# A change to a kernel

A Trainium2 kernel in raw Bass. Each change is traced through the code before it is run; then its result is given, and at the end why.

## The inputs

From the reference program:

~~~python
D_MODEL = 1024
BATCH = 1
SEQ = 2048
DEPTH = 1
CHUNK = 64
SSD_EXPAND = 2
SSD_INNER = SSD_EXPAND * D_MODEL
SSD_HEADDIM = 64
SSD_HEADS = SSD_INNER // SSD_HEADDIM
SSD_GROUPS = 4
SSD_STATE = 128
SSD_CONV = 4
SSD_CONV_DIM = SSD_INNER + 2 * SSD_GROUPS * SSD_STATE
DT_MIN = 0.001
DT_MAX = 0.1
SC_WIDTH = D_MODEL
SC_CONV = 3
N_BRANCHES = 2
_S0 = SSD_INNER
_S1 = _S0 + SSD_CONV_DIM
_S2 = _S1 + SSD_HEADS
_S3 = _S2 + SC_WIDTH
_S4 = _S3 + SC_WIDTH
_S5 = _S4 + SC_WIDTH
IN_DIM = _S5 + N_BRANCHES * D_MODEL
IN_SPLITS = (_S0, _S1, _S2, _S3, _S4, _S5)
N_EXPERTS = 32
TOP_K = 4
EXPERT_FF = D_MODEL
SWIGLU_LIMIT = 7.0
SWIGLU_ALPHA = 1.702
DN_ALPHA = (2.0 * DEPTH) ** 0.25
DN_BETA = (8.0 * DEPTH) ** -0.25
LN_EPS = 1e-5
RMS_EPS = 1e-5
N_ADA = 6
kernel_name = 'hybrid_ssd_shortconv_moe_deepnorm'
_drawn_inputs = setup_inputs
def setup_inputs(seed: int = 0) -> dict:
    key = jax.random.key(seed)
    ks = jax.random.split(key, 26)
    L, D = DEPTH, D_MODEL
    def nrm(k, shape, scale):
        return jax.random.normal(k, shape, jnp.float32) * scale
    dt0 = jnp.exp(jax.random.uniform(ks[7], (L, SSD_HEADS), jnp.float32,
                                     minval=math.log(DT_MIN), maxval=math.log(DT_MAX)))
    return {
        'x': nrm(ks[0], (BATCH, SEQ, D), 1.0),
        'c': nrm(ks[1], (BATCH, D), 1.0),
        'w_ada': nrm(ks[2], (L, D, N_ADA * D), D ** -0.5),
        'b_ada': nrm(ks[3], (L, N_ADA * D), 0.02),
        'w_in': nrm(ks[4], (L, D, IN_DIM), D ** -0.5),
        'conv_ssd_w': nrm(ks[5], (L, SSD_CONV, SSD_CONV_DIM), SSD_CONV ** -0.5),
        'conv_ssd_b': nrm(ks[6], (L, SSD_CONV_DIM), 0.02),
        'dt_bias': dt0 + jnp.log(-jnp.expm1(-dt0)),
        'a_log': jnp.log(jax.random.uniform(ks[8], (L, SSD_HEADS), jnp.float32, minval=1.0, maxval=16.0)),
        'd_skip': 1.0 + nrm(ks[9], (L, SSD_HEADS), 0.02),
        'ssd_norm_w': 1.0 + nrm(ks[10], (L, SSD_INNER), 0.02),
        'w_ssd_out': nrm(ks[11], (L, SSD_INNER, D), DN_BETA * SSD_INNER ** -0.5),
        'conv_short_w': nrm(ks[12], (L, SC_CONV, SC_WIDTH), SC_CONV ** -0.5),
        'w_short_out': nrm(ks[13], (L, SC_WIDTH, D), DN_BETA * SC_WIDTH ** -0.5),
        'b_gate': nrm(ks[14], (L, N_BRANCHES * D), 0.02),
        'w_o': nrm(ks[15], (L, D, D), DN_BETA * D ** -0.5),
        'ln1_g': 1.0 + nrm(ks[16], (L, D), 0.02),
        'ln1_b': nrm(ks[17], (L, D), 0.02),
        'w_router': nrm(ks[18], (L, D, N_EXPERTS), D ** -0.5),
        'b_router': nrm(ks[19], (L, N_EXPERTS), 0.01),
        'w_gu': nrm(ks[20], (L, N_EXPERTS, D, 2 * EXPERT_FF), D ** -0.5),
        'b_gu': nrm(ks[21], (L, N_EXPERTS, 2 * EXPERT_FF), 0.02),
        'w_down': nrm(ks[22], (L, N_EXPERTS, EXPERT_FF, D), DN_BETA * EXPERT_FF ** -0.5),
        'b_down': nrm(ks[23], (L, N_EXPERTS, D), 0.02),
        'ln2_g': 1.0 + nrm(ks[24], (L, D), 0.02),
        'ln2_b': nrm(ks[25], (L, D), 0.02),
    }
def setup_inputs(seed=0):
    import zlib
    import numpy as np
    out = dict(_drawn_inputs(seed))
    spreads = {}
    factors = {'conv_ssd_b': 8.0,
     'd_skip': 25.625,
     'ssd_norm_w': 24.592,
     'b_gate': 8.0,
     'b_router': 4.356,
     'b_gu': 8.0,
     'b_down': 8.0,
     'ln2_g': 8.285,
     'ln2_b': 8.033}
    for name, (base, spread) in spreads.items():
        noise = np.random.default_rng([zlib.crc32(name.encode()), seed]).standard_normal(out[name].shape)
        drawn = base * np.exp(spread * noise) if base else spread * noise
        out[name] = __import__('jax').numpy.asarray(drawn.astype(out[name].dtype))
    for name, factor in factors.items():
        out[name] = (out[name] * factor).astype(out[name].dtype)
    return out
~~~

## The kernel

This version passes the check below. Parts that the changes do not touch are left out, as marked.

~~~python
import math
from contextlib import ExitStack
import concourse.bass as bass
from concourse import mybir
F32 = mybir.dt.float32
F32R = mybir.dt.float32r
I32 = mybir.dt.int32
F16 = mybir.dt.float16
U32 = mybir.dt.uint32
ALU = mybir.AluOpType
ACT = mybir.ActivationFunctionType
AX = mybir.AxisListType
P = 128
D = 1024
SEQ = 2048
KD = D // P
TT = SEQ // P
INNER = 2 * D
HEADS = 32
HD = 64
# ... lines 21 to 25 left out
EXPERTS = 32
TOPK = 4
# ... lines 28 to 33 left out
BANK = 512
# ... lines 35 to 42 left out
ROW_Q = ROW_Z + N_Z
ROW_GATE = ROW_Q + N_SC
N_ROWS = ROW_GATE + N_GATE
MOE_TILES = SEQ * TOPK // P + EXPERTS
# ... lines 47 to 55 left out
def wait(eng, sem, value):
    if isinstance(value, int) and value <= 0:
        return
    eng.wait_ge(sem, value)
def apart(eng, S):
    eng.sem_inc(S.passed, 1)
# ... lines 62 to 85 left out
        self.eng, self.sem, self.n, self.k = eng, sem, 0, 0
# ... lines 87 to 94 left out
def stack(ctx, nc, phase):
    def sb(name, shape, dt=F32):
        return ctx.enter_context(nc.sbuf_tensor(f"{phase}_{name}", shape, dt))
    def ps(name, shape, dt=F32):
        return ctx.enter_context(nc.psum_tensor(f"{phase}_ps_{name}", shape, dt))
# ... lines 100 to 106 left out
class Rows:
    GROUP = 4
# ... lines 109 to 111 left out
    PARTS = 2 * KD
    def __init__(self, ctx, nc, S, sem):
        sb, ps = stack(ctx, nc, "mod")
        self.bias = [sb(f"bias{g}", [P, BANK]) for g in range(2)]
        self.heads = S.heads
        self.dt_hi, self.dt_lo = (sb(f"dt_{n}", [P, KD, HEADS], F32R) for n in ("hi", "lo"))
        self.psR = ps("row", [P, BANK])
# ... lines 119 to 133 left out
def steps_of(pe, M, h_hi, h_lo, cols, ks=range(KD)):
# ... lines 135 to 140 left out
def project_bank(pe, S, w_hi, w_lo, h_hi, h_lo, b, ks=range(KD)):
    cols = slice(b * BANK, (b + 1) * BANK)
# ... lines 143 to 146 left out
def front(nc, A, S, sem, sems, M, h_hi, h_lo):
    with ExitStack() as ctx:
        sb, ps = stack(ctx, nc, "nin")
        R = 4
        GROUP = 4
# ... lines 152 to 155 left out
        PARTS = M.PARTS
# ... lines 157 to 169 left out
        KH = KD // 2
# ... lines 171 to 177 left out
        halves, stats, sqrt_done, inverse, normed, transposed, modulated, rounded, split = (
            sem(f"nin_{n}") for n in ("halves", "stats", "sqrt", "inverse", "normed", "transposed", "modulated", "rounded", "split"))
# ... lines 180 to 267 left out
                def turn(t):
                    pe.wait_ge(normed, t + 1)
                    for half in range(2):
                        wait(pe, modulated, 2 * t + half - 1)
                        for k in range(KH):
                            m = half * KH + k
                            last = pe.transpose(psT[half][:, k, :], xt[t % R][:, m * P:(m + 1) * P], S.ident[:])
                        last.then_inc(transposed, 1)
# ... lines 276 to 403 left out
        sb, ps = stack(ctx, nc, "dec")
# ... lines 405 to 497 left out
        sb, _ = stack(ctx, nc, "prj")
        TB = SEQ // BANK
# ... lines 500 to 520 left out
        S.yo, S.late = S.kept("y", [P, 2, BANK]), S.kept("late", [P, 3, BANK])
# ... lines 522 to 524 left out
        sb, ps = stack(ctx, nc, "prj")
        TB = SEQ // BANK
# ... lines 527 to 533 left out
        stored = sems("prj_stored", 2)
# ... lines 535 to 711 left out
def scan_tiles(nc, A, S, sem, sems, h_hi, h_lo, w_hi, w_lo, gb, w_split, done, load_w, round_w, split_w):
    with ExitStack() as ctx:
        sb, ps = stack(ctx, nc, "ssd")
        GT = HG * HD // P
        UNITS = GROUPS * TT
        TB = SEQ // BANK
        BANKS = N_LATE * TB
        STEPS = 3 * KD
# ... lines 720 to 1011 left out
def branches(nc, A, S, sem, sems):
    with ExitStack() as ctx:
        sb, ps = stack(ctx, nc, "brn")
        KY, KQ = INNER // P, KD
        ITEMS = KY + KQ
        NU = D // P
        TB = SEQ // BANK
        NRAW, NSQ = 8, 4
        SECOND = 16
# ... lines 1021 to 1027 stand in the diff
        w = S.brn_w
        w_hi = [sb(f"w_hi{i}", [P, ITEMS, P], F32R) for i in range(2)]
        w_lo = [sb(f"w_lo{i}", [P, ITEMS, P], F32R) for i in range(2)]
        gates = [S.yo, S.late[:, 0:2, :]]
        ta, stored = S.ta, S.mixin_out
        tb_ = [sb(f"tb{i}", [P, BANK]) for i in range(2)]
        nw = sb("norm_w", [P, KY])
        psA = [ps(f"a{i}", [P, BANK]) for i in range(2)]
# ... lines 1036 to 1042 stand in the diff
                "part_a", "part_b", "scaled", "combined", "gates_on"))
        def middle(eng, tb, fn):
            with eng.Fori(1, NU // 2 - 1) as r:
                for s in range(2):
                    fn(r * 2 + (tb * NU + s), r * 2 + s, s)
# ... lines 1048 to 1050 left out
        with nc.Block() as block:
            @block.sync
            def _(sp):
# ... lines 1054 to 1068 left out
                def load_items(tb, items):
                    for j in items:
                        i = tb * ITEMS + j
                        src = S.y_d[j * P:(j + 1) * P] if j < KY else S.rows_d[(ROW_Q + j - KY) * P:(ROW_Q + j - KY + 1) * P]
                        if i >= NRAW:
                            sp.wait_ge(low, i - NRAW + 1)
                            if (i - NRAW) % ITEMS < KY:
                                squares = (i - NRAW) // ITEMS * KY + (i - NRAW) % ITEMS + 1
# ... lines 1077 to 1079 left out
                for tb in range(TB):
# ... lines 1081 to 1095 left out
                    if tb + 1 < TB:
                        load_items(tb + 1, range(NRAW))
                    load(tb * NU + NU - 1, NU - 1, 1, tb)
                sp.wait_ge(low, TB * ITEMS)
                apart(sp, S)
                sp.wait_ge(squared, TB * KY)
# ... lines 1102 to 1120 stand in the diff
                    middle(pool, tb, lambda u, n, s: store(u, n, s, tb))
# ... lines 1122 to 1127 stand in the diff
                    wait(act, unit_done, u - 1)
                    for c in range(W3):
                        act.wait_ge(w_in[c], 16 * u + 16)
                        act.copy(w_hi[s][:, c * KD:(c + 1) * KD, :], w[c][:]).then_inc(w_rounded, 1)
# ... lines 1132 to 1145 stand in the diff
                            round_w(tb * NU + 1, 1, 1)
                        if j < KY:
                            act.activation(hi[:, j, :], raw[j % NRAW], ACT.Identity, scale=nw[:, j:j + 1]).then_inc(rounded, 1)
                            wait(act, summed, tb * KY + j - NSQ + 1)
                            act.activation(sq[j % NSQ], raw[j % NRAW], ACT.Square).then_inc(squared, 1)
# ... lines 1151 to 1155 left out
                    wait(act, combined, tb * NU)
                    act.activation(rstd, psQ[:], ACT.Sqrt, bias=S.eps[:], scale=1.0 / INNER).then_inc(root_done, 1)
                    for s in range(2):
                        open_gates(tb * NU + s, s, s)
                    middle(act, tb, weights_and_gates)
# ... lines 1161 to 1169 stand in the diff
                    for c in range(W3):
                        part = slice(c * KD, (c + 1) * KD)
                        dve.wait_ge(w_rounded, W3 * u + c + 1)
                        dve.tensor_tensor(w_lo[s][:, part, :], w[c][:], w_hi[s][:, part, :].bitcast(F32), ALU.subtract).then_inc(w_split, 1)
# ... lines 1174 to 1180 stand in the diff
                    dve.tensor_tensor(ta[s][:], ta[s][:], gates[s][:, 0, :], ALU.mult).then_inc(scaled, 1)
# ... lines 1182 to 1187 stand in the diff
                    if j == 0:
                        wait(dve, ss_done, tb)
                        dve.tensor_copy(sqs[:], sq[0]).then_inc(summed, 1)
                    else:
                        dve.wait_ge(summed, i)
                        dve.tensor_tensor(sqs[:], sqs[:], sq[j % NSQ], ALU.add).then_inc(summed, 1)
                def items(tb, js):
                    for j in js:
                        dve.wait_ge(rounded, tb * ITEMS + j + 1)
                        if j < KY:
                            dve.scalar_tensor_tensor(out=lo[:, j, :], in0=raw[j % NRAW], scalar=nw[:, j:j + 1],
                                                     in1=hi[:, j, :].bitcast(F32), op0=ALU.mult, op1=ALU.subtract).then_inc(low, 1)
                        else:
                            dve.tensor_tensor(lo[:, j, :], raw[j % NRAW], hi[:, j, :].bitcast(F32), ALU.subtract).then_inc(low, 1)
                        if 0 < j <= KY:
                            add_square(tb, j - 1)
# ... lines 1204 to 1213 stand in the diff
                    dve.wait_ge(rstd_ready, tb + 1)
                    with dve.Fori(0, NU // 2 - 1) as r:
# ... lines 1216 to 1223 stand in the diff
                    wait(pe, combined, u - 1)
                    for k in range(ITEMS):
# ... lines 1226 to 1249 left out
def mix_out(nc, A, S, sem, sems):
    with ExitStack() as ctx:
        sb, ps = stack(ctx, nc, "mix")
# ... lines 1253 to 1256 left out
        g1, sh2, sc2 = sb("g1", [P, D]), sb("sh2", [P, D]), sb("sc2", [P, D])
        wo = S.wo
# ... lines 1259 to 1265 stand in the diff
            return [sb(f"{name}{i}", shape, dt) for i in range(R)]
        wr = sb("w_router", [P, KD, EXPERTS])
        br = sb("b_router", [P, EXPERTS])
# ... lines 1269 to 1271 left out
        hT = [wo[i][:].rearrange("p (k t) -> p k t", k=KD) for i in range(2)]
        psM = [ps(f"m{i}", [P, D]) for i in range(2)]
# ... lines 1274 to 1279 stand in the diff
        strict, ones = sb("strict", [P, P], F16), sb("ones", [P, P], F16)
        past = [sb(f"past{i}", [P, EXPERTS], F16) for i in range(C)]
        ranks = sb("ranks", [P, TOPK, EXPERTS])
        par_in, wo_rounded, wo_split = (sem(f"mix_{n}") for n in ("params", "wo_rounded", "wo_split"))
# ... lines 1284 to 1295 stand in the diff
            def _(sp):
                def load_wo(k):
# ... lines 1298 to 1307 stand in the diff
                    sp.dma_start(xt[t % R][:], A["x"][t * P:(t + 1) * P, :]).then_inc(x_in[t % R], 16)
# ... lines 1309 to 1312 left out
                sp.dma_start(wr[:], A["w_router_t"].rearrange("p (k n) -> p k n", k=KD)).then_inc(par_in, 16)
                for dst, name in ((lg, "ln1_g"), (lb, "ln1_b"), (br, "b_router")):
                    sp.dma_start(dst[:], A[name][0].partition_broadcast(P)).then_inc(par_in, 16)
                for dst, i in ((sc2, ADA_SC2), (sh2, ADA_SH2)):
# ... lines 1317 to 1332 stand in the diff
                pool.wait_ge(made, 3)
                pool.affine_select(out=strict[:], in_=ones[:], pattern=[[1, P]], compare_op=ALU.is_gt, fill=0.0,
                                   base=0, channel_multiplier=-1).then_inc(made, 1)
                def store(t):
                    s = t % R
                    pool.wait_ge(x1_ready, t + 1)
                    apart(pool, S)
                    pool.dma_start(S.x1_d[t * P:(t + 1) * P, :], x1[s][:]).then_inc(x1_out[s], 16)
                    pool.wait_ge(h_ready, t + 1)
# ... lines 1342 to 1378 stand in the diff
            @block.tensor
            def _(pe):
# ... lines 1381 to 1401 stand in the diff
                    for half in range(2):
                        wait(pe, h_kept, 2 * (t - 1) + half + 1)
                        for k in range(KH):
# ... lines 1405 to 1419 stand in the diff
                        pe.wait_ge(made, 4)
                    pe.wait_ge(choice, CHOICE * q + 5)
                    wait(pe, weighed, q)
                    pe.matmul(psR[:, cols], strict[:], S.chosen[:, q, :], start=True, stop=False)
                    pe.matmul(psR[:, cols], ones[:], past[q % C][:], start=False, stop=True).then_inc(ranked, 1)
                def count():
                    pe.wait_ge(logits, TT)
                    pe.matmul(psL[:, EXPERTS:2 * EXPERTS], ones[:], past[(TT - 1) % C][:], start=True, stop=False)
                    pe.wait_ge(choice, CHOICE * (TT - 1) + 5)
                    pe.matmul(psL[:, EXPERTS:2 * EXPERTS], ones[:], S.chosen[:, TT - 1, :], start=False, stop=True).then_inc(counted, 1)
# ... lines 1430 to 1436 stand in the diff
                        rank(t - 4)
# ... lines 1438 to 1452 stand in the diff
                        dve.wait_ge(par_in, 112)
                    dve.wait_ge(x_in[s], 16 * (t // R + 1))
                    parts = 1 if t < TT - 1 else 2
                    for part in range(parts):
                        cols = slice(part * D // parts, (part + 1) * D // parts)
                        dve.wait_ge(mixed, 2 * t + part + 3 - parts)
# ... lines 1459 to 1462 left out
                def first_moments(t):
                    s = t % R
                    for half in range(2):
                        dve.wait_ge(summed, t + 1 + (half if t == TT - 1 else 0))
                        dve.bn_stats(st[s][:, half, :], r[:, half * BANK:(half + 1) * BANK]).then_inc(halves, 1)
                def first_centre(t):
                    s = t % R
                    dve.wait_ge(halves, 2 * (t + 1))
                    apart(dve, S)
                    dve.bn_aggr(mv[s][:], st[s][:]).then_inc(stats, 1)
                    dve.wait_ge(stats, t + 1)
                    dve.scalar_tensor_tensor(out=r[:], in0=r[:], scalar=mv[s][:, 0:1], in1=lg[:], op0=ALU.subtract,
                                             op1=ALU.mult).then_inc(centred1, 1)
                def first_scale(t):
                    s = t % R
                    dve.wait_ge(root1, t + 1)
                    dve.reciprocal(rs[s][:], sd[s][:]).then_inc(inv1, 1)
                    dve.wait_ge(inv1, t + 1)
                    dve.wait_ge(centred1, t + 1)
                    wait(dve, x1_out[s], 16 * (t // R))
                    dve.scalar_tensor_tensor(out=x1[s][:], in0=r[:], scalar=rs[s][:], in1=lb[:], op0=ALU.mult,
                                             op1=ALU.add).then_inc(x1_ready, 1)
                def second_moments(t):
                    s = t % R
                    dve.wait_ge(x1_ready, t + 1)
                    for half in range(2):
                        dve.bn_stats(st2[s][:, half, :], x1[s][:, half * BANK:(half + 1) * BANK]).then_inc(halves2, 1)
                def second_centre(t):
                    s = t % R
                    dve.wait_ge(halves2, 2 * (t + 1))
                    apart(dve, S)
                    dve.bn_aggr(mv2[s][:], st2[s][:]).then_inc(stats2, 1)
                    dve.wait_ge(stats2, t + 1)
                    wait(dve, h_out[s], 16 * (t // R))
                    wait(dve, turned, 2 * (t - R + 1))
                    dve.scalar_tensor_tensor(out=xn[s][:], in0=x1[s][:], scalar=mv2[s][:, 0:1], in1=sc2[:], op0=ALU.subtract,
                                             op1=ALU.mult).then_inc(centred2, 1)
                def second_scale(t):
                    s = t % R
                    dve.wait_ge(root2, t + 1)
                    dve.reciprocal(rs2[s][:], sd2[s][:]).then_inc(inv2, 1)
                    dve.wait_ge(inv2, t + 1)
                    dve.wait_ge(centred2, t + 1)
                    dve.scalar_tensor_tensor(out=xn[s][:], in0=xn[s][:], scalar=rs2[s][:], in1=sh2[:], op0=ALU.mult,
                                             op1=ALU.add).then_inc(h_ready, 1)
# ... lines 1508 to 1516 left out
                def which_f(t):
                    dve.wait_ge(choice, CHOICE * t + 2)
                    dve.tensor_copy(idxf[:], idx[:, 0:TOPK]).then_inc(choice, 1)
                def flags(t):
                    if t == 0:
                        dve.wait_ge(made, 4)
                    dve.wait_ge(choice, CHOICE * t + 3)
                    dve.tensor_tensor(S.hot[:, t, :, :], idxf[:].unsqueeze(2).to_broadcast([P, TOPK, EXPERTS]),
                                      iota_e[:].unsqueeze(1).to_broadcast([P, TOPK, EXPERTS]), ALU.is_equal).then_inc(choice, 1)
                def choose(t):
                    dve.wait_ge(choice, CHOICE * t + 4)
                    with nc.allow_low_precision("counts up to 4"):
                        dve.tensor_reduce(S.chosen[:, t, :], S.hot[:, t, :, :].rearrange("p k e -> p e k"), AX.X, ALU.add).then_inc(choice, 1)
                def add_past(t):
                    dve.wait_ge(choice, CHOICE * t + 5)
                    wait(dve, ranked, t - C + 2)
                    dve.tensor_tensor(past[(t + 1) % C][:], past[t % C][:], S.chosen[:, t, :], ALU.add).then_inc(choice, 1)
                def weigh(t):
                    dve.wait_ge(ranked, t + 1)
                    dve.wait_ge(choice, CHOICE * t + 4)
                    wait(dve, rank_kept, t)
                    dve.tensor_tensor(ranks[:], S.hot[:, t, :, :], psR[:, t * EXPERTS:(t + 1) * EXPERTS].unsqueeze(1).to_broadcast(
                        [P, TOPK, EXPERTS]), ALU.mult).then_inc(weighed, 1)
# ... lines 1540 to 1579 stand in the diff
                        dve.wait_ge(counted, 1)
                        dve.tensor_copy(S.count[:], psL[:, EXPERTS:2 * EXPERTS]).then_inc(counted, 1)
                    if ranks_of:
                        weigh(t - 4)
                        keep_rank(t - 4)
                dve.wait_ge(rank_kept, TT)
                dve.wait_ge(counted, 2)
def route(nc, A, S, sem, sems):
    with ExitStack() as ctx:
        sb, ps = stack(ctx, nc, "rt")
        E = EXPERTS
# ... lines 1591 to 1752 left out
        sb, ps = stack(ctx, nc, "moe")
# ... lines 1754 to 1768 left out
        rows = sb("rows", [P, D])
        tok_i = sb("tok_i", [P, 1], I32)
        psG = ps("gu", [P, F2])
# ... lines 1772 to 1776 left out
        x_in, stored, homed = sem("moe_x"), sem("moe_stored"), sem("moe_homed")
# ... lines 1778 to 2057 left out
def combine(nc, A, S, sem, sems, out):
    with ExitStack() as ctx:
        sb, ps = stack(ctx, nc, "fin")
        R = 6
        Y = 4
        B = 4
# ... lines 2064 to 2079 left out
        g2_in, ln_in, bdn_in, alpha_ready, bdn_gated, copied, bdn_high, bdn_ready, turned, dense_high, dense_ready, taken, gated, added, \
            halves, stats, root, inverse, normed, ready = (sem(f"fin_{n}") for n in (
                "g2", "ln", "b_dn", "alpha", "b_dn_gated", "copied", "b_dn_high", "b_dn_ready", "turned", "dense_high", "dense_ready",
                "taken", "gated", "added", "halves", "stats", "root", "inverse", "normed", "ready"))
        row_in, stored = sems("fin_rows", R), sems("fin_stored", Y)
        with nc.Block() as block:
# ... lines 2086 to 2107 left out
            def _(pe):
# ... lines 2109 to 2113 left out
                for t in range(TT):
# ... lines 2115 to 2118 left out
                    for c in range(D // BANK):
                        cols = slice(c * BANK, (c + 1) * BANK)
                        pe.matmul(psB[t % B][:, cols], alpha[:], S.rows_of(t)[:, cols], start=True, stop=False)
                    pe.wait_ge(gated, t + 1)
                    for c in range(D // BANK):
                        cols = slice(c * BANK, (c + 1) * BANK)
# ... lines 2125 to 2129 left out
                    for c in range(D // BANK):
                        cols = slice(c * BANK, (c + 1) * BANK)
# ... lines 2132 to 2197 left out
def build(nc, A, out):
    with ExitStack() as top:
        in_use = []
        def sem(name):
            in_use.append(nc.alloc_semaphore(name=name))
            return in_use[-1]
# ... lines 2204 to 2207 left out
        def sems(name, n):
            return [sem(f"{name}{i}") for i in range(n)]
        def dram(name, shape, dt=F32):
            return nc.dram_tensor(name, shape, dt).ap()
        S = Shared()
        S.passed = nc.alloc_semaphore(name="passed")
        S.ada_d = dram("ada_scratch", (1, 4 * D))
# ... lines 2215 to 2221 stand in the diff
        S.sum_d = dram("sum_scratch", (SEQ + P, D))
        S.dense_d = dram("dense_scratch", (SEQ * EXPERTS, 1))
        sb, _ = stack(top, nc, "keep")
        S.ident = sb("ident", [P, P])
        S.tri = sb("tri", [P, P])
        S.ones = sb("ones", [P, P])
        S.eps = sb("eps", [P, 1])
        S.bank_stores, S.y_stores = N_LATE * SEQ // BANK // 3, GROUPS * TT // 2
        S.y_out, S.bank_out, S.brn_w_in = ([nc.alloc_semaphore(name=f"{name}{i}") for i in range(n)]
                                           for name, n in (("y_out", 2), ("bank_out", 3), ("brn_w", 3)))
# ... lines 2232 to 2235 left out
        S.prj_w = kept("w0", [P, KD, P])
        S.brn_w, S.w0 = [S.prj_w], []
# ... lines 2238 to 2240 left out
        S.w_hi0, S.w_lo0 = S.w0
        with ExitStack() as ctx:
# ... lines 2243 to 2249 left out
            with ExitStack() as hctx:
                sb, _ = stack(hctx, nc, "h")
                h_hi = sb("hi", [P, KD, SEQ], F32R)
                h_lo = sb("lo", [P, KD, SEQ], F32R)
# ... lines 2254 to 2257 left out
                _, ps = stack(first_psum, nc, "prj")
# ... lines 2259 to 2271 left out
        sb, _ = stack(top, nc, "keep")
        S.probs = sb("probs", [P, TT * TOPK])
        S.logits = sb("logits", [P, TT * EXPERTS])
        S.dense = S.logits
        S.slot_token = sb("slot_token", [P, MOE_COLS], I32)
        S.slot_home = sb("slot_home", [P, MOE_COLS], I32)
        S.slot_prob = sb("slot_prob", [P, MOE_COLS], I32)
        S.expert = sb("expert", [P, MOE_COLS], I32)
        S.fresh = sb("fresh", [P, MOE_COLS], I32)
# ... lines 2281 to 2290 stand in the diff
            def routed(name, shape, dt=F32):
                return routing.enter_context(nc.sbuf_tensor(f"route_{name}", shape, dt, side="right"))
            S.hot, S.chosen = routed("hot", [P, TT, TOPK, EXPERTS], F16), routed("chosen", [P, TT, EXPERTS], F16)
            S.top, S.rank, S.count = routed("top", [P, TT, 8]), routed("rank", [P, TT * TOPK]), routed("count", [P, EXPERTS])
            mix_out(nc, A, S, sem, sems)
        S.spent = in_use[:]
        in_use.clear()
        sb, _ = stack(top, nc, "keep")
        S.w_gu = [sb(f"w_gu{c}", [P, D * 2 * FF // GU_ROWS]) for c in range(GU_ROWS // P)]
        S.gu_in, S.x1_in = sems("gu_in", len(S.w_gu)), sems("x1_in", len(S.w_gu))
        S.dense_out = sem("dense_out")
        S.rows_of = lambda t: S.w_gu[t // 4][:, t % 4 * D:(t % 4 + 1) * D]
# ... lines 2303 to 2308 left out
def layouts(i):
# ... lines 2310 to 2319 left out
    def col_tiles(w, width=P):
        rows, n = w.shape
# ... lines 2322 to 2368 left out
~~~

## The check

Each version is built for the chip and then run in the instruction-level simulator with its race detector on. The run must end, and the outputs must be finite and agree with the reference within bounds. A version can fail by a data race, a semaphore race, a deadlock, NaN or inf, wrong values, a read of memory that it has not written, or a refusal by the build. The simulator fills memory that was never written with NaN and refuses most reads of bytes that still belong to an earlier tile. The race detector takes semaphore waits and drains, with what follows from them, as order. Queue order serves between TensorE's matmuls and transposes, except in the row-tile case below; on another engine it does not order a compute instruction's write after an earlier compute instruction's read, whatever the distance. It also counts as data races, when nothing orders them, two engines on one PSUM bank and 32-partition quadrant, reads included; two matmuls from different row tiles of one tiling mode into one bank and quadrant; and two Pool instructions in which different Q7 cores both read or both write the same 16 partitions, the cores being counted from each operand's start partition. A wait on an engine's compute instruction covers its earlier compute instructions. Most reads of SBUF or PSUM bytes last written under another tensor's name are refused, padding included.

## Change 1, to the kernel above

~~~diff
--- before.py
+++ after.py
@@ -1021,7 +1021,7 @@
         raw = [S.wo[i // 2][:, i % 2 * BANK:(i % 2 + 1) * BANK] for i in range(NRAW)]
         hi = sb("hi", [P, ITEMS, BANK], F32R)
         lo = sb("lo", [P, ITEMS, BANK], F32R)
-        sq = [S.m[i // 2][:, i % 2 * BANK // P:(i % 2 + 1) * BANK // P, :].rearrange("p k t -> p (k t)") for i in range(NSQ)]
+        sq = [S.squares[i // 2][:, i % 2 * BANK // P:(i % 2 + 1) * BANK // P, :].rearrange("p k t -> p (k t)") for i in range(NSQ)]
         sqs = sb("sq_sum", [P, BANK])
         rstd = S.late[:, 2, :]
         W3 = ITEMS // KD
@@ -1036,7 +1036,7 @@
         psB = [ps(f"b{i}", [P, BANK]) for i in range(2)]
         psQ = ps("squares", [P, BANK])
         raw_in, w_in, gates_in = sems("brn_raw", NRAW), S.brn_w_in, sems("brn_gates", 2)
-        squared = sem("brn_squared")
+        squared, out_rounded, out_split = sem("brn_squared"), sem("brn_out_rounded"), sem("brn_out_split")
         nw_in, rounded, low, summed, w_rounded, w_split, item_used, unit_done, ss_done, root_done, rstd_ready, part_a, \
             part_b, scaled, combined, gates_on = (sem(f"brn_{n}") for n in (
                 "nw", "rounded", "low", "summed", "w_rounded", "w_split", "item_used", "unit", "ss", "root", "rstd",
@@ -1102,19 +1102,13 @@
                 apart(sp, S)
                 for k, dst in enumerate(S.wo):
                     sp.dma_start(dst[:], A["w_o"][k * P:(k + 1) * P, :]).then_inc(S.wo_in[k], 16)
-                sp.wait_ge(summed, TB * KY)
-                apart(sp, S)
-                for s in range(2):
-                    sp.wait_ge(stored[s], 16 * NU // 2)
-                    apart(sp, S)
-                for t, dst in enumerate(S.m):
-                    sp.dma_start(dst[:], S.mixin_d[:, t * P:(t + 1) * P].rearrange("(k p) t -> p k t", p=P)).then_inc(S.m_in[t], 16)
             @block.gpsimd
             def _(pool):
                 def store(u, n, s, tb):
-                    pool.wait_ge(combined, u + 1)
+                    pool.wait_ge(out_split, u + 1)
                     apart(pool, S)
-                    pool.dma_start(S.mixin_d[bass.ds(n * P, P), tb * BANK:(tb + 1) * BANK], ta[s][:]).then_inc(stored[s], 16)
+                    for part, src in zip(S.mixin_d, (tb_[s], ta[s])):
+                        pool.dma_start(part[bass.ds(n * P, P), tb * BANK:(tb + 1) * BANK], src[:]).then_inc(stored[s], 16)
                 for tb in range(TB):
                     for s in range(2):
                         store(tb * NU + s, s, s, tb)
@@ -1122,6 +1116,13 @@
                     if tb + 1 < TB:
                         store(tb * NU + NU - 2, NU - 2, 0, tb)
                         store(tb * NU + NU - 1, NU - 1, 1, tb)
+                pool.wait_ge(summed, TB * KY)
+                apart(pool, S)
+                for s in range(2):
+                    pool.wait_ge(stored[s], 32 * NU // 2)
+                    apart(pool, S)
+                for dst, part in zip(S.m, S.mixin_d):
+                    pool.dma_start(dst[:], part[:, 0:P].rearrange("(k p) t -> p k t", p=P).bitcast(F32R)).then_inc(S.m_in[0], 16)
             @block.scalar
             def _(act):
                 def round_w(u, n, s):
@@ -1132,14 +1133,22 @@
                 def open_gates(u, n, s):
                     act.wait_ge(gates_in[s], 16 * (u - s) + 32)
                     act.activation(gates[s][:], gates[s][:], ACT.Sigmoid).then_inc(gates_on, 1)
+                def round_out(u, s):
+                    act.wait_ge(combined, u + 1)
+                    act.copy(tb_[s][:].bitcast(F32R), ta[s][:]).then_inc(out_rounded, 1)
                 def weights_and_gates(u, n, s):
                     round_w(u, n, s)
                     open_gates(u, n, s)
+                    round_out(u - 2, s)
                 act.wait_ge(nw_in, 16)
                 for tb in range(TB):
                     round_w(tb * NU, 0, 0)
+                    if tb:
+                        round_out(tb * NU - 2, 0)
                     for j in range(ITEMS):
                         i = tb * ITEMS + j
+                        if tb and j == SECOND + 4:
+                            round_out(tb * NU - 1, 1)
                         act.wait_ge(raw_in[j % NRAW], 16 * (i // NRAW + 1))
                         wait(act, item_used, (tb - 1) * ITEMS + j + 1 if tb else 0)
                         if j == ITEMS - 4:
@@ -1161,9 +1170,11 @@
                     ends(tb, weights_and_gates)
                 for s in range(2):
                     u, n = TB * NU - 2 + s, NU - 2 + s
-                    act.wait_ge(combined, u + 1)
+                    round_out(u, s)
+                    act.wait_ge(out_split, u + 1)
                     apart(act, S)
-                    act.dma_start(S.mixin_d[n * P:(n + 1) * P, (TB - 1) * BANK:TB * BANK], ta[s][:]).then_inc(S.last_out, 16)
+                    for part, src in zip(S.mixin_d, (tb_[s], ta[s])):
+                        act.dma_start(part[n * P:(n + 1) * P, (TB - 1) * BANK:TB * BANK], src[:]).then_inc(S.last_out, 16)
             @block.vector
             def _(dve):
                 def split_w(u, n, s):
@@ -1174,7 +1185,7 @@
                 def combine(u, n, s):
                     dve.wait_ge(unit_done, u + 1)
                     dve.wait_ge(gates_on, u + 1)
-                    wait(dve, stored[s], 8 * (u - s))
+                    wait(dve, stored[s], 16 * (u - s))
                     dve.tensor_tensor(ta[s][:], psA[s][:], rstd, ALU.mult).then_inc(part_a, 1)
                     dve.tensor_tensor(tb_[s][:], psB[s][:], gates[s][:, 1, :], ALU.mult).then_inc(part_b, 1)
                     dve.wait_ge(part_a, u + 1)
@@ -1182,6 +1193,9 @@
                     dve.wait_ge(part_b, u + 1)
                     dve.wait_ge(scaled, u + 1)
                     dve.tensor_tensor(ta[s][:], ta[s][:], tb_[s][:], ALU.add).then_inc(combined, 1)
+                def split_out(u, s):
+                    dve.wait_ge(out_rounded, u + 1)
+                    dve.tensor_tensor(ta[s][:].bitcast(F32R), ta[s][:], tb_[s][:], ALU.subtract).then_inc(out_split, 1)
                 def add_square(tb, j):
                     i = tb * KY + j
                     dve.wait_ge(squared, i + 1)
@@ -1204,10 +1218,14 @@
                 dve.wait_ge(nw_in, 16)
                 for tb in range(TB):
                     split_w(tb * NU, 0, 0)
+                    if tb:
+                        split_out(tb * NU - 2, 0)
                     items(tb, range(SECOND))
                     if tb:
                         combine(tb * NU - 1, NU - 1, 1)
                     items(tb, range(SECOND, ITEMS))
+                    if tb:
+                        split_out(tb * NU - 1, 1)
                     split_w(tb * NU + 1, 1, 1)
                     dve.wait_ge(root_done, tb + 1)
                     dve.reciprocal(rstd, rstd).then_inc(rstd_ready, 1)
@@ -1216,8 +1234,11 @@
                         for s in range(2):
                             combine(r * 2 + (tb * NU + s), r * 2 + s, s)
                             split_w(r * 2 + (tb * NU + s + 2), r * 2 + s + 2, s)
+                            split_out(r * 2 + (tb * NU + s), s)
                     combine(tb * NU + NU - 2, NU - 2, 0)
+                split_out(TB * NU - 2, 0)
                 combine(TB * NU - 1, NU - 1, 1)
+                split_out(TB * NU - 1, 1)
             @block.tensor
             def _(pe):
                 def unit(u, n, s, first=None, last=False):
@@ -1259,7 +1280,11 @@
         NWO = len(wo)
         def pair(name, shape, dt=F32):
             return [sb(f"{name}{i}", shape, dt) for i in range(2)]
-        mt, mt_hi, mt_lo = S.m, pair("m_hi", [P, KD, P], F32R), pair("m_lo", [P, KD, P], F32R)
+        NM = 3
+        mt_hi, mt_lo = ([S.m[n]] + [sb(f"m_{name}{i}", [P, KD, P], F32R) for i in range(1, NM)] for n, name in enumerate(("hi", "lo")))
+        hp = pair("partial", [P, P])
+        GROUPED = P // EXPERTS
+        pick = sb("pick", [P, EXPERTS])
         R = 4
         C = 4
         def ring(name, shape, dt=F32):
@@ -1274,6 +1299,7 @@
         KH = KD // 2
         psT = [ps(f"t{i}", [P, KH, P]) for i in range(2)]
         psL = ps("logits", [P, BANK])
+        psG = [psL[:, (i + 1) * P:(i + 2) * P] for i in range(2)]
         psR = ps("rank", [P, TT * EXPERTS])
         iota_e = sb("iota_e", [P, EXPERTS])
         idx, idxf = sb("idx", [P, 8], U32), sb("idxf", [P, TOPK])
@@ -1284,12 +1310,12 @@
         wo_in, t_in = S.wo_in, S.m_in
         x1_out, h_out = sems("mix_x1_out", R), sems("mix_h_out", R)
         x_in = sems("mix_x_in", R)
-        made, choice, ranked, weighed, rank_kept, counted = (sem(f"mix_{n}") for n in (
-            "made", "choice", "ranked", "weighed", "rank_kept", "counted"))
+        made, choice, ranked, weighed, rank_kept, counted, grouped, partial, picks = (sem(f"mix_{n}") for n in (
+            "made", "choice", "ranked", "weighed", "rank_kept", "counted", "grouped", "partial", "picks"))
         CHOICE = 6
-        m_rounded, m_split, mixed, gated, summed, halves, stats, root1, inv1, centred1, x1_ready, halves2, stats2, \
+        mixed, gated, summed, halves, stats, root1, inv1, centred1, x1_ready, halves2, stats2, \
             root2, inv2, centred2, h_ready, turned, h_kept, routed, logits = (sem(f"mix_{n}") for n in (
-                "m_rounded", "m_split", "mixed", "gated", "summed", "halves", "stats", "root1", "inv1", "centred1",
+                "mixed", "gated", "summed", "halves", "stats", "root1", "inv1", "centred1",
                 "x1", "halves2", "stats2", "root2", "inv2", "centred2", "h", "turned", "h_kept", "routed", "logits"))
         with nc.Block() as block:
             @block.sync
@@ -1298,10 +1324,6 @@
                     wait(sp, wo_split, k - NWO + 1)
                     apart(sp, S)
                     sp.dma_start(wo[k % NWO][:], A["w_o"][k * P:(k + 1) * P, :]).then_inc(wo_in[k % NWO], 16)
-                def load_m(t):
-                    wait(sp, m_split, t - 1)
-                    apart(sp, S)
-                    sp.dma_start(mt[t % 2][:], S.mixin_d[:, t * P:(t + 1) * P].rearrange("(k p) t -> p k t", p=P)).then_inc(t_in[t % 2], 16)
                 def load_x(t):
                     wait(sp, summed, t - R + 1)
                     apart(sp, S)
@@ -1317,16 +1339,23 @@
                     sp.dma_start(dst[:], S.ada_d[0, i * D:(i + 1) * D].partition_broadcast(P)).then_inc(par_in, 16)
                 load_x(1)
                 for t in range(2, TT):
-                    if t == TT - BANK // P:
-                        for part in S.mixin_out:
-                            sp.wait_ge(part, 16 * (D // P * SEQ // BANK // 2 - 1))
-                            apart(sp, S)
-                        sp.wait_ge(S.last_out, 32)
-                        apart(sp, S)
-                    load_m(t)
                     load_x(t)
             @block.gpsimd
             def _(pool):
+                def load_m(t):
+                    if t == TT - BANK // P:
+                        for part in S.mixin_out:
+                            pool.wait_ge(part, 32 * (D // P * SEQ // BANK // 2 - 1))
+                            apart(pool, S)
+                        pool.wait_ge(S.last_out, 64)
+                        apart(pool, S)
+                    wait(pool, mixed, 2 * (t - NM + 1))
+                    apart(pool, S)
+                    for dst, part in zip((mt_hi, mt_lo), S.mixin_d):
+                        pool.dma_start(dst[t % NM][:], part[:, t * P:(t + 1) * P].rearrange("(k p) t -> p k t", p=P).bitcast(F32R)).then_inc(
+                            t_in[t % NM], 16)
+                for t in range(1, NM):
+                    load_m(t)
                 pool.iota(iota_e[:], [[1, EXPERTS]], base=0, channel_multiplier=0, allow_small_or_imprecise_dtypes=True).then_inc(made, 1)
                 pool.memset(ones[:], 1.0).then_inc(made, 1)
                 pool.memset(past[0][:], 0.0).then_inc(made, 1)
@@ -1342,37 +1371,38 @@
                     apart(pool, S)
                     pool.dma_start(S.h2_d[t * P:(t + 1) * P, :], xn[s][:]).then_inc(h_out[s], 16)
                 for t in range(TT):
+                    if t + NM < TT:
+                        load_m(t + NM)
                     store(t)
                 for s in range(R):
                     pool.wait_ge(x1_out[s], 16 * TT // R)
                     pool.wait_ge(h_out[s], 16 * TT // R)
             @block.scalar
             def _(act):
-                def round_m(t):
-                    act.wait_ge(t_in[t % 2], 16 * (t // 2 + 1))
-                    wait(act, mixed, 2 * (t - 1))
-                    act.copy(mt_hi[t % 2][:], mt[t % 2][:]).then_inc(m_rounded, 1)
                 def first_root(t):
                     act.wait_ge(stats, t + 1)
                     act.activation(sd[t % R][:], mv[t % R][:, 1:2], ACT.Sqrt, bias=S.eps[:]).then_inc(root1, 1)
                 def second_root(t):
                     act.wait_ge(stats2, t + 1)
                     act.activation(sd2[t % R][:], mv2[t % R][:, 1:2], ACT.Sqrt, bias=S.eps[:]).then_inc(root2, 1)
+                def keep_partial(t):
+                    act.wait_ge(grouped, t + 1)
+                    wait(act, routed, t - 1)
+                    act.copy(hp[t % 2][:], psG[t % 2]).then_inc(partial, 1)
                 def keep_h(t):
-                    wait(act, routed, t - 1)
+                    wait(act, grouped, t - 1)
                     for half in range(2):
                         act.wait_ge(turned, 2 * t + half + 1)
                         act.copy(hT[t % 2][:, half * KH:(half + 1) * KH, :], psT[half][:]).then_inc(h_kept, 1)
-                round_m(0)
                 for k in range(KD):
                     act.wait_ge(wo_in[k % NWO], 16 * (k // NWO + 1))
                     act.copy(wo_hi[:, k, :], wo[k % NWO][:]).then_inc(wo_rounded, 1)
-                for t in range(TT + 2):
-                    if t + 1 < TT:
-                        round_m(t + 1)
+                for t in range(TT + 3):
+                    if t >= 3:
+                        keep_partial(t - 3)
                     if 1 <= t <= TT:
                         first_root(t - 1)
-                    if t >= 2:
+                    if 2 <= t < TT + 2:
                         keep_h(t - 2)
                     if 1 <= t <= TT:
                         second_root(t - 1)
@@ -1381,21 +1411,21 @@
                 def mix_step(t, half, k):
                     s, cols = t % 2, slice(half * BANK, (half + 1) * BANK)
                     for n, (x, w) in enumerate(((mt_hi, wo_hi), (mt_hi, wo_lo), (mt_lo, wo_hi))):
-                        last = pe.matmul(psM[s][:, cols], x[s][:, k, :], w[:, k, cols], start=(k == 0 and n == 0),
+                        last = pe.matmul(psM[s][:, cols], x[t % NM][:, k, :], w[:, k, cols], start=(k == 0 and n == 0),
                                          stop=(k == KD - 1 and n == 2))
                     if k == KD - 1:
                         last.then_inc(mixed, 1)
                 def first_mix():
-                    pe.wait_ge(m_split, 1)
+                    pe.wait_ge(t_in[0], 32)
                     for k in range(KD):
                         pe.wait_ge(wo_split, k + 1)
                         for half in range(2):
                             mix_step(0, half, k)
-                def mix(t, half):
-                    if half == 0:
-                        pe.wait_ge(m_split, t + 1)
+                def mix(t, half, ks=range(KD)):
+                    if half == 0 and ks.start == 0:
+                        pe.wait_ge(t_in[t % NM], 32 * (t // NM + 1))
                         wait(pe, gated, t - 1)
-                    for k in range(KD):
+                    for k in ks:
                         mix_step(t, half, k)
                 def turn(t):
                     pe.wait_ge(h_ready, t + 1)
@@ -1405,15 +1435,23 @@
                             m = half * KH + k
                             last = pe.transpose(psT[half][:, k, :], xn[t % R][:, m * P:(m + 1) * P], S.ident[:])
                         last.then_inc(turned, 1)
-                def route(t):
+                def group(t):
                     if t == 0:
                         pe.wait_ge(par_in, 112)
-                    wait(pe, logits, t)
+                    wait(pe, partial, t - 1)
                     for k in range(KD):
                         if k % KH == 0:
                             pe.wait_ge(h_kept, 2 * t + k // KH + 1)
-                        last = pe.matmul(psL[:, 0:EXPERTS], hT[t % 2][:, k, :], wr[:, k, :], start=(k == 0), stop=(k == KD - 1))
-                    last.then_inc(routed, 1)
+                        j = k % GROUPED
+                        last = pe.matmul(psG[t % 2][j * EXPERTS:(j + 1) * EXPERTS, :], wr[:, k, :], hT[t % 2][:, k, :],
+                                         start=k < GROUPED, stop=k >= KD - GROUPED)
+                    last.then_inc(grouped, 1)
+                def route(t):
+                    if t == 0:
+                        pe.wait_ge(picks, GROUPED)
+                    pe.wait_ge(partial, t + 1)
+                    wait(pe, logits, t)
+                    pe.matmul(psL[:, 0:EXPERTS], hp[t % 2][:], pick[:], start=True, stop=True).then_inc(routed, 1)
                 def rank(q):
                     cols = slice(q * EXPERTS, (q + 1) * EXPERTS)
                     if q == 0:
@@ -1430,7 +1468,11 @@
                 first_mix()
                 for t in range(1, TT + 2):
                     if t < TT:
-                        mix(t, 0)
+                        mix(t, 0, range(0, KH))
+                    if t >= 3:
+                        route(t - 3)
+                    if t < TT:
+                        mix(t, 0, range(KH, KD))
                     if t >= 2:
                         turn(t - 2)
                     if t >= 4:
@@ -1438,15 +1480,13 @@
                     if t < TT:
                         mix(t, 1)
                     if t >= 2:
-                        route(t - 2)
+                        group(t - 2)
+                route(TT - 1)
                 rank(TT - 2)
                 count()
                 rank(TT - 1)
             @block.vector
             def _(dve):
-                def split_m(t):
-                    dve.wait_ge(m_rounded, t + 1)
-                    dve.tensor_tensor(mt_lo[t % 2][:], mt[t % 2][:], mt_hi[t % 2][:].bitcast(F32), ALU.subtract).then_inc(m_split, 1)
                 def residual(t):
                     s = t % R
                     if t == 0:
@@ -1540,40 +1580,39 @@
                 def keep_rank(t):
                     dve.wait_ge(weighed, t + 1)
                     dve.tensor_reduce(S.rank[:, t * TOPK:(t + 1) * TOPK], ranks[:], AX.X, ALU.add).then_inc(rank_kept, 1)
-                split_m(0)
                 for k in range(KD):
                     dve.wait_ge(wo_rounded, k + 1)
                     dve.tensor_tensor(wo_lo[:, k, :], wo[k % NWO][:], wo_hi[:, k, :].bitcast(F32), ALU.subtract).then_inc(wo_split, 1)
+                for j in range(GROUPED):
+                    rows = slice(j * EXPERTS, (j + 1) * EXPERTS)
+                    dve.tensor_copy(pick[rows, :], S.ident[rows, rows]).then_inc(picks, 1)
                 for t in range(TT + 4):
                     normed, routes, ranks_of = 1 <= t <= TT, 3 <= t < TT + 3, 4 <= t < TT + 4
                     if normed:
                         residual(t - 1)
-                    if t + 1 < TT:
-                        split_m(t + 1)
+                        first_moments(t - 1)
                     if routes:
                         keep_logits(t - 3)
                     if normed:
-                        first_moments(t - 1)
+                        first_centre(t - 1)
                     if routes:
                         best(t - 3)
                     if normed:
-                        first_centre(t - 1)
+                        first_scale(t - 1)
                     if routes:
                         which(t - 3)
                     if normed:
-                        first_scale(t - 1)
+                        second_moments(t - 1)
                     if routes:
                         which_f(t - 3)
                     if normed:
-                        second_moments(t - 1)
+                        second_centre(t - 1)
                     if routes:
                         flags(t - 3)
                     if normed:
-                        second_centre(t - 1)
+                        second_scale(t - 1)
                     if routes:
                         choose(t - 3)
-                    if normed:
-                        second_scale(t - 1)
                     if routes and t < TT + 2:
                         add_past(t - 3)
                     if t == TT + 3:
@@ -2215,7 +2254,7 @@
         S.rows_d = dram("rows_scratch", (N_ROWS * P, SEQ))
         S.sums_d = dram("sums_scratch", (1, TT * HEADS * P))
         S.y_d = dram("y_scratch", (INNER, SEQ))
-        S.mixin_d = dram("mixin_scratch", (D, SEQ))
+        S.mixin_d = [dram(f"mixin_{n}_scratch", (D, SEQ)) for n in ("hi", "lo")]
         S.x1_d = dram("x1_scratch", (SEQ, D))
         S.h2_d = dram("h2_scratch", (SEQ, D))
         S.b_gu_d = dram("b_gu_scratch", (EXPERTS, 2 * FF))
@@ -2281,10 +2320,14 @@
         S.tiles = sb("tiles", [P, 3], I32)
         with ExitStack() as mctx:
             sb, _ = stack(mctx, nc, "mix")
-            S.wo, S.m = [sb(f"wo{i}", [P, D]) for i in range(4)], [sb(f"m{i}", [P, KD, P]) for i in range(2)]
+            S.wo, S.m = [sb(f"wo{i}", [P, D]) for i in range(4)], []
+            for n in ("hi", "lo"):
+                at = nc.sbuf_base
+                S.m.append((sb(f"sq_{n}", [P, KD, P]), nc.alloc_sbuf_tensor_at(f"mix_m_{n}0", [P, KD, P], F32R, offset=at)))
+            S.squares, S.m = zip(*S.m)
             S.ta, S.mixin_out = [sb(f"out{i}", [P, BANK]) for i in range(2)], sems("brn_stored", 2)
             S.last_out = sem("brn_last_stored")
-            S.wo_in, S.m_in = sems("mix_wo", 4), sems("mix_in", 2)
+            S.wo_in, S.m_in = sems("mix_wo", 4), sems("mix_in", 3)
             in_use.extend(S.y_out + S.bank_out + S.brn_w_in)
             branches(nc, A, S, sem, sems)
             across.close()
~~~

### Trace

1. Hunks in order.
- `sq` moves from `S.m` to `S.squares`. Semaphores `out_rounded` and `out_split` are added.
- The load of the first mixer tiles moves from SP to Pool. `store` sends two DMAs, from `tb_[s]` and `ta[s]`, into a hi and a lo DRAM tensor.
- ScalarE gains `round_out`, VectorE gains `split_out`, and the `stored` count in `combine` doubles.
- In `mix_out`, `mt_hi` and `mt_lo` become three-slot rings. `hp`, `pick`, and `psG` (columns 128 to 383 of `psL`) appear. `load_m` moves to Pool.
- `round_m` and `split_m` are removed, and `keep_partial` is added. The old `route` becomes `group` plus a small `route`.
- The VectorE order in the tile loop is shifted by one place.
- `build` makes `mixin_d` a pair, and places the slot 0 tiles over the square buffers with `alloc_sbuf_tensor_at`.

2. Are the `stored` counts right? Each unit now gives 32. `wait(dve, stored[s], 16 * (u - s))` at u=2 is 32, one unit; at u=30 it is 480, fifteen units. The next unit of a slot cannot be stored before the previous one has landed, so an intermediate count is unambiguous. Pool's 32*8//2 = 128 is four units, which is tb 0. `load_m(12)` waits for 32*15 = 480 and for `last_out` 64, which is four DMAs. These agree.

3. Does the hi/lo split overwrite live data? `combine(u)` ends with ta = ta + tb. `round_out` waits `combined >= u+1` and writes `tb_[s]`. `split_out` waits `out_rounded >= u+1` and writes `ta[s]`, and the store waits `out_split`. `combine(u+2)` waits for the store. The data is ordered through the whole chain.

4. Can the new waits lock? VectorE runs combine(u), split_w(u+2), split_out(u); ScalarE runs round_w(u+2), open_gates(u+2), round_out(u). ScalarE needs only `combined` u+1, which precedes both. At a tb edge, `round_out(tb*NU-1)` at j=20 needs the combine after item 15, whose roundings are already issued. The final pair runs combine 30, split 30, combine 31, split 31 against round 30, DMA, round 31. No cycle is printed.

5. Who writes slot 0 before its read? Pool waits `summed >= TB*KY`, so every square has been read. Each DMA then fills a whole [P, KD, P] tile under the new name, and PE waits `t_in[0] >= 32`. The DMA has a float32r destination; the Trainium skill's DMA page counts that as a cast and allows it only from GpSimd, and these are issued on Pool.

6. The `m` ring: `load_m(t)` waits `mixed >= 2*(t-2)`, so mix(t-3) has finished. For t=3 this is 2. PE waits 32*(t//3+1), which is 64 at t=3. `load_m(4)` follows `store(0)`, whose wait on VectorE covers `combine(31)` and its 480. This closes.

7. Are the operands of `group` legal? `wr[:, k, :]` gives 32 output rows and `psG[j*32:(j+1)*32]` starts at a quadrant. `start=k < 4` opens each quadrant once, and k=4..7 adds. The four open groups lie in separate quadrants, so the zero regions do not meet. `pick` is four stacked 32x32 identities, each copied within its own quadrant, and PE waits `picks >= 4`. The sum over j gives the logits. Arithmetic holds.

8. `hp` and `hT` slots: `keep_partial(t)` waits `routed >= t-1`, so route(t-2) has read the slot. `keep_h(t)` waits `grouped >= t-1`. Both slots are free in time.

9. `psL` is [P, 512] fp32, one bank. It now holds the logits at 0:32, the counts at 32:64 and both `psG` slots. The Trainium skill's PSUM page has two engines at once on one bank and quadrant as a collision whatever the columns, reads against reads included. So every PE write of `group` needs order against VectorE's `keep_logits` and ScalarE's `keep_partial`. The body of `keep_logits` is left out; its place between `routed` and `logits` and the wait `wait(pe, logits, t)` in `route` show it reading `psL[:, 0:EXPERTS]`.

10. `group(T)` against `keep_partial(T-1)`: route(T-1) stands earlier in the same PE iteration with `pe.wait_ge(partial, t + 1)`. Ordered for every T.

11. `group(t-2)` against `keep_logits(t-3)` in PE iteration t. `group` itself waits only `partial` and `h_kept`, no longer `logits`. Middle trip, t=8: group(6) waits h_kept 13, from keep_h(6) in ScalarE iteration 8. Before it stands first_root(7), with `stats >= 8`. That is first_centre(7) in VectorE iteration 8, issued after keep_logits(5). A wait on an engine's compute instruction covers its earlier compute instructions, so order exists, through `first_root`.

12. Last trip, t = TT+1 = 17. PE does route(14), turn(15), rank(13), group(15).
- ScalarE iteration 17 has keep_partial(14) and keep_h(15). `first_root` is guarded by `1 <= t <= TT`, so it is absent.
- keep_h(15) waits `grouped >= 14` and `turned` 31 and 32. turn(15) waits `h_ready >= 16`, which is second_scale(15) in VectorE iteration 16.
- rank(13) waits `choice >= 83`, which is choose(13), and `weighed >= 13`, which is weigh(12). Both belong to VectorE iteration 16.
- keep_logits(14) is in VectorE iteration 17, after all of those.
- The wait `partial >= 14` and the last second_root (stats2 16, iteration 16) reach no further.

13. Is there another link from keep_logits(14) to group(15)? route(14) asks `logits >= 14`, which is keep_logits(13). On PE, `logits` 15 is first asked for by route(15), after group(15). The wait of keep_logits(14) on route(14) orders only its start. Nothing makes PE's writes to `psG[1]` wait for VectorE's read of the same bank, over all four quadrants.

14. The same gap reaches ScalarE: keep_partial(15) waits `grouped >= 16` and `routed >= 14`, neither of which covers keep_logits(14). That is a second unordered pair on this bank, read against read. `count()` waits `logits >= 16`, so its own writes are safe.

15. Remaining: route(t-3) waits partial t-2, whose producer keep_partial(t-3) waits group(t-3) from the previous PE iteration. Live. The space total cannot be formed from the printed lines.

16. Weighing: values, counts and liveness hold as printed. The fault is a missing order on the `psL` bank at the last tile, group(15) against keep_logits(14), because the steady-state order came through `first_root`, which stops at t = TT. In time the read would probably finish first, but a detector that goes by waits should report it on any schedule. The forecast is a data race as a PSUM bank conflict.

Verdict before the run: it fails with a data race (chance of passing: 12 in 100).

### Result

The version failed with a data race.

~~~text
RaceCondition: Single-core race (core 0)
WRITE(mix_xn1) without proper synchronization with prior op READ(brn_tb0) that updates brn_last_stored to 16, but this WRITE only waited on brn_last_stored >= 0 since its last clear or decrement (80 increments before that are not counted). The prior op is SDMA packets on HWDGE queue of Activation (qActDynamicHW) engines 0,1,2,3,4,5,6,7,8,9,10,11,12,13,14,15 (#164 on engine 0).
Prior Instruction I-13743 : ACT DMACopy out=[dt.float32@mixin_hi_scratch_set+1574400:[[2048, 128], [1, 512]]] in=[dt.float32@brn_tb0_set:[[512, 128], [1, 512]]] queue=qActDynamicHW mode=Copy oob_is_err=True cce_op=AluOpType.bypass single_packet=False ant_dge_precooked=True  update:S[brn_last_stored]+=16
Current Instruction I-18453 : DVE TensorScalarPtr wait:S[mix_stats2]>=2 out=[dt.float32@mix_xn1_set:[[1024, 128], [1, 1024]]] in=[dt.float32@mix_x11_set:[[1024, 128], [1, 1024]], dt.float32@mix_mv21_set:[[2, 128], [1, 1]], dt.float32@mix_sc2_set:[[1024, 128], [1, 1024]]] op0=AluOpType.subtract reverse0=False op1=AluOpType.mult reverse1=False apply_transpose=False is_tensor_scalar_addr=False is_scalar_tensor_tensor=True is_tensor_tensor_scan=False negate_second_output=False  update:S[mix_centred2]++1
~~~

## Trying a fix

The message names ScalarE's last store of `brn_tb0` to `mixin_hi`, increment 16 of `brn_last_stored`, as a read still open when VectorE writes `mix_xn1` in `second_centre(1)`. The writer has no wait on that semaphore. Before the change the final stores read only `ta`, which `build` allocates as `S.ta` beside the mixer; `zip(S.mixin_d, (tb_[s], ta[s]))` now also reads `tb_`, which belongs to `branches` and whose bytes `mix_out` reuses. Only `load_m(12)` on Pool waits for `last_out` 64. Pool's own stores are covered by 480 in `combine(30)` and `combine(31)`. VectorE needs all four last DMAs, 64, before its first write of the `xn` ring; keeping `tb_` alive would cost unknown space. Steps 12 to 14 name a second missing order, `group(15)` against `keep_logits(14)` on `psL`; `group(t)` has to wait for `logits >= t`.

~~~diff
--- before.py
+++ after.py
@@ -1440,4 +1440,5 @@
                         pe.wait_ge(par_in, 112)
                     wait(pe, partial, t - 1)
+                    wait(pe, logits, t)
                     for k in range(KD):
                         if k % KH == 0:
@@ -1534,4 +1535,6 @@
                     dve.bn_aggr(mv2[s][:], st2[s][:]).then_inc(stats2, 1)
                     dve.wait_ge(stats2, t + 1)
+                    if t == 0:
+                        dve.wait_ge(S.last_out, 64)
                     wait(dve, h_out[s], 16 * (t // R))
                     wait(dve, turned, 2 * (t - R + 1))
~~~

The count 64 is four DMAs of 16, all issued in the earlier phase, so VectorE cannot lock on it, and every `xn` write follows. `group(t)` waits for `keep_logits(t-1)`, whose `route(t-1)` stands earlier in the same PE iteration, so that closes too and also orders `keep_partial(15)`. No space is added. The risk is another reused byte range whose neighbours are in left-out lines, or a fault that the first one hid. Chance of passing: 77 in 100.

The patched version passed the check.

The run confirms that the two added waits leave no fault that the check reports; nothing was run on a chip. The patch cures the reported fault, giving up overlap of VectorE's first `xn` write with the last stores. The `group` hunk was not tested alone and rests partly on the left-out body of `keep_logits`. "unknown space" is loose: two fp32 `[P, BANK]` tiles take 4 KiB per partition; only the total is unprinted.

## Why change 1 failed

The message and the Trainium skill's DMA page point to the rule: a compute engine's write to bytes that an earlier DMA reads must be ordered after that DMA's completion; for this store, issued by ScalarE, that takes a wait for its full completion count, or order that follows from such a wait. In the passing kernel `tb_` was read only by VectorE's final add, so no DMA could outlive its bytes. A chip has the same missing order and could store overwritten hi values. The DMA was issued much earlier and likely finishes first, so harm is only possible (not run).

The trace in hindsight. The forecast was right, but by another cause. Steps 12 and 13 decided it, on the `psL` bank; the message names another pair. Step 3 is false: "`combine(u+2)` waits for the store" has no instance for u=30 and u=31, since the last combine is 31, and "ordered through the whole chain" fails there. Step 16 is false in naming the `psL` bank as the fault met first. The recount of group(15) against keep_logits(14) holds: `choice` 83, `weighed` 13 and `h_ready` 16 all come from VectorE iteration 16. It rests partly on the left-out body of `keep_logits`. No run reported that pair, and the patched version orders it, so whether the check would have refused it is open. The message neither confirms nor refutes the counts of steps 2 and 6; recounted from the code, they hold.

To carry over. When a DMA whose wait comes in a later phase gains a new source, check which scope owns that buffer, and whether every write to the reused bytes is ordered after that DMA's completion.
